# A change to a kernel

A Trainium2 kernel in raw Bass. Each change is traced through the code before it is run; then its result is given, and at the end why.

## The inputs

From the reference program:

~~~python
D_MODEL = 1024
BATCH = 1
SEQ = 512
DEPTH = 2
MIX_WIDTH = 2 * D_MODEL
RET_WIDTH = MIX_WIDTH // 4
SSD_WIDTH = MIX_WIDTH // 2
FOX_WIDTH = MIX_WIDTH // 4
RET_HEAD_DIM = 128
RET_HEADS = RET_WIDTH // RET_HEAD_DIM
SSD_HEAD_DIM = 64
SSD_HEADS = SSD_WIDTH // SSD_HEAD_DIM
SSD_GROUPS = 2
SSD_STATE = 128
CONV_K = 4
CONV_DIM = SSD_WIDTH + 2 * SSD_GROUPS * SSD_STATE
FOX_HEAD_DIM = 64
FOX_HEADS = FOX_WIDTH // FOX_HEAD_DIM
CHUNK = 128
Q_BLOCK = 128
ROPE_BASE = 10000.0
EPS = 1e-6
IN_SIZES = (RET_WIDTH, RET_WIDTH, RET_WIDTH, RET_WIDTH,
            CONV_DIM, SSD_HEADS, SSD_WIDTH,
            FOX_WIDTH, FOX_WIDTH, FOX_WIDTH, FOX_WIDTH,
            FOX_HEADS)
N_IN = sum(IN_SIZES)
IN_OFFSETS = tuple(int(v) for v in np.cumsum(IN_SIZES)[:-1])
D_MIX = D_MODEL
D_FF = 2816
NSA_HEADS = 8
NSA_KV_GROUPS = 2
NSA_HEAD_DIM = 64
NSA_GROUP_SIZE = NSA_HEADS // NSA_KV_GROUPS
NSA_OUT = NSA_HEADS * NSA_HEAD_DIM
NSA_KV_DIM = NSA_KV_GROUPS * NSA_HEAD_DIM
def setup_inputs(seed=0):
    out = dict(first_inputs(seed))
    for name, value in second_inputs(seed + 1).items():
        if name != "x":
            out[name + "_2"] = value
    return out
def setup_inputs(seed=0):
    import zlib
    import numpy as np
    out = dict(_drawn_inputs(seed))
    spreads = {}
    factors = {'norm_g': 5.457,
     'conv_b': 6.82,
     'd_skip': 114.6,
     'ssd_norm_g': 8.0,
     'b_forget': 3.563,
     'final_g': 2.686,
     'cmp_pe_2': 5.096,
     'gla_wa2_2': 3.189,
     'gla_ba_2': 8.0,
     'gla_norm_g_2': 7.535}
    for name, (base, spread) in spreads.items():
        noise = np.random.default_rng([zlib.crc32(name.encode()), seed]).standard_normal(out[name].shape)
        drawn = base * np.exp(spread * noise) if base else spread * noise
        out[name] = __import__('jax').numpy.asarray(drawn.astype(out[name].dtype))
    for name, factor in factors.items():
        out[name] = (out[name] * factor).astype(out[name].dtype)
    return out
~~~

## The kernel

This version passes the check below. Parts that the changes do not touch are left out, as marked.

~~~python
from collections import Counter
from contextlib import ExitStack
import numpy as np
import concourse.bass as bass
from concourse import mybir
from concourse.alu_op_type import AluOpType as ALU
F32 = mybir.dt.float32
F32R = mybir.dt.float32r
I32 = mybir.dt.int32
ACT = mybir.ActivationFunctionType
AX = mybir.AxisListType
P = 128
# ... lines 13 to 28 left out
FH, FD = 8, 64
# ... lines 30 to 52 left out
def split3(ap, a):
    return ap.rearrange("p (a b) -> p a b", a=a)
# ... lines 55 to 97 left out
def build(nc, dr, out):
    ctx = ExitStack()
    with ctx:
# ... lines 101 to 106 left out
        def sem(name):
            if stages:
                named[name] += 1
                s = stages[-1].stack.enter_context(nc.semaphore(f"{name}_of_{named[name]}"))
                stages[-1].sems.append(s)
                return s
            s = holder[0].enter_context(nc.semaphore(name))
            scope.append(s)
            return s
# ... lines 116 to 132 left out
        PS = ctx.enter_context(nc.psum_tensor("PS", [P, 8, 512], F32))
# ... lines 134 to 141 left out
        XS = xs_all[:, :].rearrange("p (a k t) -> p a k t", a=2, k=KD)
# ... lines 143 to 156 left out
        class Arena:
# ... lines 158 to 162 left out
            def take(self, n):
# ... lines 164 to 170 left out
            def link(ins):
                n[0] += 1
                ins.then_inc(s, 1)
                eng.wait_ge(s, n[0])
# ... lines 175 to 180 left out
        class Project:
# ... lines 182 to 221 left out
            def run(self, pe, j, part, between=None, ready=None):
                u, kind, c, m, ncols, kt = self.jobs[j]
                pe.wait_ge(self.stream.low, u + 1)
                if j >= 2 and j not in self.banks:
                    pe.wait_ge(self.evacuated, j - 1)
                w = [WP[:, self.stream.slot(u), a, 0:kt * ncols].rearrange("p (k n) -> p k n", k=kt) for a in range(2)]
                for k in range(kt):
                    if ready is not None:
                        pe.wait_ge(ready, k + 1)
                    if between and k in between:
                        between[k](pe)
                    for n, (a, b) in enumerate(((0, 0), (0, 1), (1, 0))):
                        start, stop = k == 0 and n == 0, k == kt - 1 and n == 2
                        if kind == "f":
                            last = pe.matmul(PS[0:m, self.bank(j), :], w[a][:, k, c:c + m], part(b, k),
                                             start=start, stop=stop)
                        else:
                            last = pe.matmul(PS[:, j % 2, 0:m], part(a, k)[:, c * P:(c + 1) * P], w[b][:, k, :],
                                             start=start, stop=stop)
                last.then_inc(self.projected, 1)
            def after(self, j, act):
                u = self.jobs[j][0] if j >= 0 else -1
                if j + 1 == len(self.jobs) or self.jobs[j + 1][0] != u:
                    self.stream.round(act, act.copy, RAW, WP, u + 1 + SLOTS)
        tokens = lambda a, k: XS[:, a, k, :]
# ... lines 247 to 304 left out
            def scalar(self, act):
                for s in range(1, self.steps):
                    self.exponential(act, s)
# ... lines 308 to 334 left out
        class PairedAttention:
# ... lines 336 to 375 left out
                last.then_inc(self.turned, 1)
            def weigh(self, pe, s):
                pe.wait_ge(self.copied[0], s + 1)
                pe.wait_ge(self.copied[1], s + 1)
                if s % 3 == 0 and s:
                    pe.wait_ge(self.taken, s // 3)
                for tile, i, at in self.tiles_of(s):
                    w, j, _ = self.place(tile)
                    for t in range(i + 1):
                        for b in range(2):
                            last = pe.matmul(PS[64 * b:64 * b + 64, 6, i * P:(i + 1) * P], self.vf(w, j // 2, t),
                                             self.pt[:, s % 2, b, at + t * P:at + (t + 1) * P],
                                             start=(t == 0), stop=(t == i))
                last.then_inc(self.weighted, 1)
            def tensor(self, pe, after):
                for s in range(self.steps):
                    self.turn(pe, s, 0)
                    self.turn(pe, s, 1)
                    if s + 2 < self.steps:
                        self.score(pe, s + 2)
                    if s >= 1:
                        self.weigh(pe, s - 1)
                    after(s)
                self.weigh(pe, self.steps - 1)
            def exponentials(self, act, s):
                done = 2 * self.before(s)
                for b in range(2):
                    for tile, i, at in self.tiles_of(s):
                        done += 1
                        n = (i + 1) * P
                        act.wait_ge(self.smax, done)
# ... lines 407 to 413 stand in the diff
                    if s >= 2:
                        act.wait_ge(self.weighted, s - 1)
                    act.copy(self.pt[:, s % 2, 1, 0:n], PS[:, 5, 0:n]).then_inc(self.copied[1], 1)
                for s in range(self.steps):
# ... lines 418 to 425 stand in the diff
                take(act, self.steps // 3 - 1)
            def vector(self, dve, after):
                def maximum(s):
                    dve.wait_ge(self.scored, s + 1)
                    if s >= 2:
                        dve.wait_ge(self.turned, 2 * (s - 1))
                    for b in range(2):
                        for tile, i, at in self.tiles_of(s):
                            n = (i + 1) * P
                            dve.tensor_tensor_reduce(self.p[:, s % 2, b, at:at + n], PS[:, 2 * (s % 2) + b, at:at + n],
                                                     const("causal")[:, T - n:T], -(HD ** -0.5), 3.0e38, ALU.add, ALU.min,
                                                     self.nm[:, 2 * tile + b:2 * tile + b + 1]).then_inc(self.smax, 1)
                def copy(s):
                    n = self.blocks(s) * P
                    dve.wait_ge(self.turned, 2 * s + 1)
                    if s >= 2:
                        dve.wait_ge(self.weighted, s - 1)
                    dve.tensor_copy(self.pt[:, s % 2, 0, 0:n], PS[:, 4, 0:n]).then_inc(self.copied[0], 1)
                maximum(0)
                for s in range(self.steps):
                    if s + 1 < self.steps:
                        maximum(s + 1)
                    copy(s)
                    after(s)
        COS, SIN = spec[:, C1N:C1N + T], spec[:, C1N + T:C1N + 2 * T]
        first = ExitStack()
        m_all = sb("m_all", 16 * T, stack=first)
        mod = sb("mod", 40, stack=first)
        small = sb("small", 516, stack=first)
        M = split3(m_all[:, :], 16)
        raw_mod = small[:, 500:516]
# ... lines 457 to 565 left out
            def scalar(self, act):
                n = self.norm
                for k in range(KD):
                    act.wait_ge(n.scaled, k + 1)
                    act.activation(XS[:, 0, k, :], self.tile(k), ACT.Identity,
                                   bias=msb[:, k:k + 1]).then_inc(n.high, 1)
# ... lines 572 to 580 left out
            def scalar(self, act):
                for k in range(KD):
                    act.wait_ge(self.norm.scaled, k + 1)
                    act.copy(XS[:, 0, k, :], X[:, k, :]).then_inc(self.high, 1)
# ... lines 585 to 627 left out
        class RetentionBuffers:
            def __init__(self):
                ar = Arena("retention", 15360)
                self.q4, self.k4, self.qd4 = (split3(ar.take(4 * T), 4) for _ in range(3))
                self.v4 = split3(ar.take(4 * T), 4)
                self.kd4 = ar.take(4 * 384).rearrange("p (h c d) -> p h c d", h=4, c=3)
                self.sT_ = ar.take(4 * T)
                self.S_ = ar.take(3 * T)
                self.rr_ = ar.take(4 * T)
                self.early, self.squares = ar.t[:, 0:6 * T], split3(ar.t[:, 6 * T:14 * T], KD)
                self.c_row, self.scratch = self.S_[:, 0:D], self.sT_[:, 0:D]
        gate_rows = lambda l, u: of_layer("w_gate", l * (NADA - NEARLY) + u)
        ada_rows = lambda l, u: of_layer("w_next", l * NEARLY + u)
        def dot_rows(dve, rows, scratch, c_row, dst, done, earlier):
            for n in range(2):
                if earlier + n:
                    dve.wait_ge(done, earlier + n)
                dve.tensor_tensor_reduce(scratch, rows[:, n * D:(n + 1) * D], c_row, 1.0, 0.0, ALU.mult, ALU.add,
                                         dst[:, n:n + 1]).then_inc(done, 1)
        def retention(block, l, streams, before, B, free):
            stream, projected, evacuated, proj, J = (streams.stream, streams.projected, streams.evacuated,
                                                     streams.proj, streams.J)
            s_gl = [sem(f"gate_loaded_{i}") for i in range(2)]
            s_gu = sem("gate_unit_used")
            s_rot = sem("rotated")
            s_gt = sem("gate_taken")
            s_qd = sem("q_decayed")
            s_kt = sem("k_turned")
            s_kd = sem("k_decayed")
            s_rs = sem("ret_scored")
            s_rd = sem("ret_scores_decayed")
            s_ds = sem("ret_state_products")
            s_st = sem("ret_state_ready")
            s_ro = sem("ret_output")
            s_rq = sem("ret_squared")
# ... lines 663 to 668 stand in the diff
            deck = spec[:, 1024:1028]
            q4, k4, qd4, v4, kd4 = B.q4, B.k4, B.qd4, B.v4, B.kd4
            sT, S = split3(B.sT_, 4), split3(B.S_, 3)
            raw, swp = split3(B.rr_[:, 0:2 * T], 2), split3(B.rr_[:, 2 * T:4 * T], 2)
            rr = M[:, 12:16, :]
            sq = q4
            gate = split3(m_all[:, 4 * T:12 * T], 2)
            jq, jg, jv = J["rq"], J["rg"], J["rv"]
            nj = J["dtf"]
            @block.sync
            def _(sp):
                sp.wait_ge(*free)
                for n in range(2):
                    sp.dma_start(gate[:, n, 0:UNIT], gate_rows(l, n)).then_inc(s_gl[n], 16)
                stream.send(sp, RAW, 4)
                for n in range(2, NADA - NEARLY):
                    sp.wait_ge(s_gu, 2 * (n - 1))
                    sp.dma_start(gate[:, n % 2, 0:UNIT], gate_rows(l, n)).then_inc(s_gl[n % 2], 16)
                    stream.send(sp, RAW, 4 + n - 1)
                stream.send(sp, RAW, streams.end_r + 2 * SLOTS)
            @block.gpsimd
            def _(pool):
                if not l:
                    pool.wait_ge(stream.low, 1)
                stream.lower(pool, RAW, WP, streams.end_r + SLOTS)
            @block.tensor
            def _(pe):
                proj.begin(pe, (0, 1), before)
                for j in range(2, nj):
                    proj.run(pe, j, tokens)
                for h in range(RH):
# ... lines 700 to 708 left out
                        pe.wait_ge(s_rd, c - 1)
                    for h in range(RH):
                        last = pe.matmul(PS[:, 6 + c % 2, h * P:(h + 1) * P], k4[:, h, c * P:(c + 1) * P],
                                         q4[:, h, c * P:(c + 1) * P], start=True, stop=True)
                    last.then_inc(s_rs, 1)
                pe.wait_ge(evacuated, nj)
                for c in range(NT - 1):
                    if c == 0:
                        pe.wait_ge(s_kd, RH)
                    if c >= 2:
                        pe.wait_ge(s_st, c - 1)
                    for h in range(RH):
                        last = pe.matmul(PS[:, 4 + c % 2, h * P:(h + 1) * P], kd4[:, h, c, :],
                                         v4[:, c, h * P:(h + 1) * P], start=True, stop=True)
                    last.then_inc(s_ds, 1)
                pe.wait_ge(s_qd, RH)
                for c in range(NT):
                    pe.wait_ge(s_rd, c + 1)
                    if c:
                        pe.wait_ge(s_st, c)
                    for h in range(RH):
                        o = PS[:, c, h * P:(h + 1) * P]
                        last = pe.matmul(o, v4[:, c, h * P:(h + 1) * P], sT[:, c, h * P:(h + 1) * P],
                                         start=True, stop=(c == 0))
                        if c:
                            last = pe.matmul(o, S[:, c - 1, h * P:(h + 1) * P],
                                             qd4[:, h, c * P:(c + 1) * P], start=False, stop=True)
                    last.then_inc(s_ro, 1)
                pe.wait_ge(s_rq, NT)
                for h in range(RH):
# ... lines 739 to 744 stand in the diff
                for j in range(nj):
                    if j:
                        proj.after(j - 1, act)
                    act.wait_ge(projected, j + 1)
                    b = PS[:, proj.bank(j), :]
                    if j < jg:
                        if j >= 2:
                            act.wait_ge(s_rot, j - 1)
                        act.copy(raw[:, j % 2, :], b)
                        act.copy(swp[0:64, j % 2, :], b[64:128, :])
                        act.copy(swp[64:128, j % 2, :], b[0:64, :]).then_inc(evacuated, 1)
                    elif j < jv:
                        act.activation(M[:, j - jg, :], b, ACT.Silu).then_inc(evacuated, 1)
                    else:
                        u, t = divmod(j - jv, NT)
                        act.copy(v4[:, t, u * UC:(u + 1) * UC], b[:, 0:UC]).then_inc(evacuated, 1)
                proj.after(nj - 1, act)
                for c in range(NT):
                    act.wait_ge(s_ro, c + 1)
                    act.activation(sq[:, :, c * P:(c + 1) * P], split3(PS[:, c, :], 4),
                                   ACT.Square).then_inc(s_rq, 1)
                for h in range(RH):
                    act.wait_ge(s_rn, h + 1)
                    act.activation(rr[:, h, :], PS[:, 4 + h, :], ACT.Sqrt, bias=EPS,
                                   scale=1.0 / P).then_inc(s_rr, 1)
            @block.vector
            def _(dve):
                link = chain(dve, s_rv)
                before.vector(dve)
                for j in range(8):
# ... lines 775 to 779 left out
                    if j < 4:
                        dve.wait_ge(s_rot, j + 1)
                        dve.tensor_tensor(split3(qd4[:, j, :], 4), split3(q4[:, j, :], 4),
                                          repeat(decq[:, j * P:(j + 1) * P], 4), ALU.mult).then_inc(s_qd, 1)
                    if j % 2:
                        n = j // 2
                        dve.wait_ge(s_gl[n % 2], 16 * (n // 2 + 1))
                        dot_rows(dve, gate[:, n % 2, :], B.scratch, B.c_row, msb[:, 16 + 2 * n:18 + 2 * n],
                                 s_gu, 2 * n)
                dve.wait_ge(s_gu, 2 * (NADA - NEARLY))
                dve.tensor_tensor(msb[:, 16:24], msb[:, 16:24], p1("b_ada")[:, 16:24], ALU.add).then_inc(s_gt, 1)
                dve.wait_ge(s_gt, 1)
                for h in range(RH):
                    dve.wait_ge(s_kt, h + 1)
                    dve.tensor_scalar(kd4[:, h, :, :], split3(PS[:, 4 + h % 2, 0:384], 3), deck[:, h:h + 1],
                                      None, ALU.mult).then_inc(s_kd, 1)
                for c in range(NT):
                    dve.wait_ge(s_rs, c + 1)
                    dve.tensor_tensor(sT[:, c, :], PS[:, 6 + c % 2, :], decayT, ALU.mult).then_inc(s_rd, 1)
                for c in range(NT - 1):
                    dve.wait_ge(s_ds, c + 1)
                    if c == 0:
                        dve.tensor_copy(S[:, 0, :], PS[:, 4, :]).then_inc(s_st, 1)
                        continue
                    dve.wait_ge(s_st, c)
                    for h in range(RH):
                        last = dve.scalar_tensor_tensor(
                            S[:, c, h * P:(h + 1) * P], S[:, c - 1, h * P:(h + 1) * P], decay_chunk[h],
                            PS[:, 4 + c % 2, h * P:(h + 1) * P], ALU.mult, ALU.add)
                    last.then_inc(s_st, 1)
# ... lines 810 to 816 stand in the diff
            nxt = l + 1 < DEPTH
            s_zm = sem("z_multiplied")
            s_par = sem("next_parameters_loaded")
            s_aug = sem("fox_bias_rows_loaded")
            s_fb = sem("fox_bias_rows_ready")
            s_ft = sem("fox_output_turned")
            s_fe = sem("fox_output_copied")
            s_nl = [sem(f"next_ada_loaded_{i}") for i in range(3)]
            s_nc, s_ns, s_nu = sem("c_row_loaded"), sem("c_row_activated"), sem("next_ada_used")
            parts = MixedParts()
            nb = lambda n: sem("ssd_" + n)
            s_dw, s_dr = nb("decays_stored"), [nb(f"decays_loaded_{i}") for i in range(2)]
            s_sv, s_ab, s_ex, s_w1, s_ln = (nb(x) for x in (
                "vector_step", "gate_magnitudes", "gate_exp", "gate_one_plus", "gate_log"))
            s_a, s_lf, s_sm, s_smt, s_ea = (nb(x) for x in (
                "steps_ready", "log_forget_ready", "cumulative_sums", "cumulative_sums_taken", "decays_ready"))
            s_al, s_cv, s_si, s_bt, s_btc = (nb(x) for x in (
                "a_exp", "convolved", "conv_activated", "b_turned", "b_turned_copied"))
            s_cb, s_cbm, s_xt, s_xtc, s_xd = (nb(x) for x in (
                "cb_products", "cb_masked", "x_turned", "x_turned_copied", "x_scaled"))
            s_sg, s_le, s_we, s_y, s_yt = (nb(x) for x in (
                "log_decay_ready", "decay_ready", "weights_ready", "y_products", "y_taken"))
            s_sd, s_ss2, s_xdd, s_q2, s_r2, s_yn = (nb(x) for x in (
                "state_products", "state_ready", "x_state_scaled", "y_squared", "y_rms", "y_normed"))
            s_tr, s_ev, s_nf = (nb(x) for x in ("y_turned", "y_turned_copied", "negated_copied"))
            s_pad = nb("conv_padding_zeroed")
            s_dt, s_rn2 = nb("steps_turned"), nb("retention_normed")
            s_yz = nb("y_gated")
            dtf = split3(small[:, 0:96], 4)
            mag = split3(small[:, 96:192], 4)
# ... lines 847 to 850 left out
            A_ = ar.take(16 * T)
# ... lines 852 to 861 left out
            fox_v_ = ar.take(4 * T)
            fox_v, fox_g = split3(fox_v_, 4), split3(ar.take(4 * T), 4)
            rows_of_c = ar.t[:, 11776:12800], ar.t[:, 9728:10752]
            xt_ = ar.take(NT * D)
# ... lines 866 to 879 left out
            jd, jb, jx, jv, jg, jz, jq, jk, je = (J[x] for x in ("dtf", "bc", "xs", "fv", "fg", "z", "fq", "fk", "out"))
# ... lines 881 to 885 left out
            att = Attention("fox", FH, q, lambda h: k[:, h, :],
# ... lines 887 to 896 left out
            def _(sp):
# ... lines 898 to 904 left out
                    sp.wait_ge(parts.low, 16)
                    for u in range(NEARLY):
                        if u >= 3:
                            sp.wait_ge(s_nu, 2 * (u - 2))
                        sp.dma_start(next_ada[:, u % 3, :], ada_rows(l + 1, u)).then_inc(s_nl[u % 3], 16)
                        stream.send(sp, RAW, streams.end_in + 2 * SLOTS + u + 1)
                else:
                    sp.dma_start(par[:, 0:KD], dr["final_g"]).then_inc(s_par, 16)
                    sp.dma_start(spec[:, 0:C2N], dr["c2"]).then_inc(s_par, 16)
                    stream.send(sp, RAW, n)
                for b in range(2):
                    sp.wait_ge(stream.low, n - 1 + b)
                    after.load_first(sp, b)
                sp.wait_ge(s_par, 16 if nxt else 32)
            @block.gpsimd
            def _(pool):
                pool.memset(pre[:, :, 0:3], 0.0).then_inc(s_pad, 1)
                stream.lower(pool, RAW, WP, streams.end_in + SLOTS)
                pool.wait_ge(projected, je)
                pool.wait_ge(s_rn2, 1)
                for k_ in range(12):
                    if k_ >= 4:
                        pool.wait_ge(s_ev, k_ - 3)
                    pool.tensor_copy(xs16[:, k_, :], M[:, k_, :]).then_inc(parts.high, 1)
                pool.wait_ge(att.scored, att.steps)
                for k_ in range(12):
                    pool.wait_ge(parts.high, k_ + 1)
                    pool.tensor_tensor(low16[:, k_, :], M[:, k_, :], xs16[:, k_, :].bitcast(F32),
                                       ALU.subtract).then_inc(parts.low, 1)
                stream.lower(pool, RAW, WP, len(stream.units))
                for b in range(2):
# ... lines 936 to 943 stand in the diff
                                        ident[0:24, 0:24])
                last.then_inc(s_dt, 1)
                for j in range(jb + 1, jx):
                    proj.run(pe, j, tokens)
                pe.wait_ge(s_a, 1)
                for c in range(NT):
                    pe.matmul(PS[:, 4, c * SH:(c + 1) * SH], triu, aa[:, c, :], start=True, stop=True)
                    pe.matmul(PS[:, 4, 64 + c * SH:64 + (c + 1) * SH], ones, aa[:, c, :], start=True, stop=True)
                for c in range(NT):
                    last = pe.matmul(PS[0:SH, 5, c * P:(c + 1) * P], aa[:, c, :], triu, start=True, stop=True)
                last.then_inc(s_sm, 1)
                pe.wait_ge(s_lf, 1)
                for c in range(NT):
                    for b in range(c + 1):
                        last = pe.matmul(PS[0:FH, 6, c * P:(c + 1) * P], lg[:, b, 16:24],
                                         triu if b == c else ones, start=(b == 0), stop=(b == c))
                last.then_inc(s_sm, 1)
                pe.wait_ge(s_si, 4)
                pe.wait_ge(s_smt, 3)
                for g in range(SG):
                    for c in range(NT - 1):
                        last = pe.transpose(PS[:, 4 + g, c * P:(c + 1) * P], bcf[:, g, c * P:(c + 1) * P], ident)
                    last.then_inc(s_bt, 1)
                for g in range(SG):
                    for c in range(NT):
                        last = pe.matmul(PS[:, 6 + g, c * P:(c + 1) * P], bcf[:, g, c * P:(c + 1) * P],
                                         bcf[:, 2 + g, c * P:(c + 1) * P], start=True, stop=True)
                    last.then_inc(s_cb, 1)
                def turn_x(n):
                    pe.wait_ge(s_si, 4 + n + 1)
# ... lines 974 to 981 left out
                for j in range(jx, jv + 2):
                    proj.run(pe, j, tokens)
# ... lines 984 to 1012 left out
                for s in range(8):
                    proj.run(pe, jv + 2 + 2 * s, tokens)
                    proj.run(pe, jv + 3 + 2 * s, tokens)
                    outputs(s)
                for j in range(jz + 2, jk):
                    proj.run(pe, j, tokens)
# ... lines 1019 to 1028 left out
                for n in range(2):
                    proj.run(pe, jk + n, tokens, {2 * i + 1: turn_y(4 * n + i) for i in range(4)})
                for j in range(jk + 2, je - 1):
                    proj.run(pe, j, tokens)
                def first_score(s):
                    def score(pe):
# ... lines 1035 to 1037 left out
                        att.score(pe, s)
                    return score
                proj.run(pe, je - 1, tokens, {3: first_score(0), 6: first_score(1)})
                pe.wait_ge(evacuated, je)
                att.tensor(pe)
# ... lines 1043 to 1046 left out
                pe.wait_ge(att.taken, 2)
# ... lines 1048 to 1052 left out
                for f in range(NT):
                    if f == 0:
                        pe.wait_ge(att.taken, NT)
# ... lines 1056 to 1072 left out
                for m in range(2, KD):
                    proj.run(pe, je + m, mixed_parts, {15: norm.first_sums} if m == KD - 1 else None)
                norm.last_sums(pe, je % 2)
            @block.scalar
            def _(act):
                def evacuate(j):
                    proj.after(j - 1, act)
                    act.wait_ge(projected, j + 1)
                    b = PS[:, j % 2, :]
                    if j < jb:
                        act.copy(dtfT, b[0:24, :]).then_inc(evacuated, 1)
                    elif j < jv:
                        n = j - jb
# ... lines 1086 to 1119 left out
                evacuate(jd)
                evacuate(jb)
# ... lines 1122 to 1126 left out
                for j in range(jb + 1, jx):
                    evacuate(j)
                    activate(j - jb - 1)
# ... lines 1130 to 1208 left out
                att.exponential(act, 0)
                evacuate(je - 1)
                proj.after(je - 1, act)
                att.scalar(act)
# ... lines 1213 to 1222 left out
                for m in range(KD):
                    proj.after(je + m, act)
# ... lines 1225 to 1227 left out
            def _(dve):
# ... lines 1229 to 1252 left out
                def convolve(n):
                    dve.wait_ge(evacuated, jb + n + 1)
# ... lines 1255 to 1347 left out
                def finish_gate(n):
                    g = split3(fox_g[:, tiles[n], :], FH)
                    dve.wait_ge(att.prob, 2 * FH * (n // 2 + 1))
                    link(dve.reciprocal(rinv[:, n % 2, :], att.of_tile(att.rs, n)))
                    link(dve.tensor_tensor(g, g, spread(rinv[:, n % 2, :], FD), ALU.mult))
                def finish_tile(n):
                    g = split3(fox_g[:, tiles[n], :], FH)
                    dve.wait_ge(att.weighted, 2 * FH * (n // 2 + 1))
                    dve.tensor_tensor(g, g, split3(PS[:, att.bank(tiles[n]), :], FH), ALU.mult).then_inc(att.taken, 1)
                    dve.wait_ge(att.taken, n + 1)
                att.vector(dve, finish_gate, finish_tile)
# ... lines 1359 to 1366 left out
                for m in range(KD):
                    j = je + m
                    if m == KD - 1:
                        for b in range(1):
                            dve.wait_ge(projected, je + 7 + b)
                            after.round_first(dve, b)
# ... lines 1373 to 1388 left out
                after.round_first(dve, 1)
# ... lines 1390 to 1543 left out
            def scalar(self, act, split=True):
                for k in range(KD):
                    act.wait_ge(self.moved, NORM["ready", k])
                    if split:
                        act.activation(XS[:, 0, k, :], X[:, k, :], ACT.Identity,
                                       bias=self.bias[:, k:k + 1]).then_inc(self.high, 1)
                    act.activation(X[:, k, :], X[:, k, :], ACT.Identity,
                                   bias=self.bias[:, k:k + 1]).then_inc(self.done, 1)
# ... lines 1552 to 1558 left out
        class FeedForward:
# ... lines 1560 to 1591 left out
            def build(self, block, before, after):
                ar = Arena(f"ffn{self.half}", 4 * T)
                hid = ar.parts(f"hidden_parts{self.half}", 2 * KF * T).rearrange("p (a k t) -> p a k t", a=2, k=KF)
                self.gs, self.pt = gs, pt = split3(ar.take(2 * T), 2), split3(ar.take(2 * T), 2)
# ... lines 1596 to 1600 left out
                def _(sp):
# ... lines 1602 to 1617 left out
                    if after:
                        for n in range(2):
                            sp.wait_ge(self.low, KF + 2 * KD - 1 + n)
                            after.load_first(sp, n)
                @block.gpsimd
                def _(pool):
# ... lines 1624 to 1630 left out
                    if after:
                        for n in range(2):
                            after.lower_first(pool, n)
# ... lines 1634 to 1701 left out
                def _(dve):
# ... lines 1703 to 1730 left out
                    def prepare(m, b):
# ... lines 1732 to 1734 left out
                        elif after:
                            dve.wait_ge(self.multiplied, v - 1)
                            after.round_first(dve, b)
                    ln.gather(dve, evacuate, lambda m: prepare(m, 0), lambda m: prepare(m, 1))
                return ln
        def mixer_streams(l, offset):
# ... lines 1741 to 1747 left out
            J = {}
# ... lines 1749 to 1769 left out
        def mix_tokens(block, l, streams, before, mixing):
# ... lines 1771 to 1778 left out
            def take(n):
                at[0] += n
                return room[:, at[0] - n:at[0]]
            q = split3(take(4 * T), 4)
            kd_ = take(4 * T).rearrange("p (w g t) -> p w g t", w=2, g=2)
            v = split3(take(1024), 4)
            pcs = take(1024)
            pc, glT = split3(pcs, 4), pcs[0:24, 0:T]
            pct = split3(take(1024), 2)
            vbd = split3(take(512), 2)
            kc_, sw = take(64), take(576)
            gl = split3(take(96), 4)
            nm = take(64)
            rs, cf = (take(64).rearrange("p (w i h) -> p w i h", w=2, i=4) for _ in range(2))
            mx, den, dcy = take(8), take(8), take(8)
            xg, mag, e1, one, lgt, gaT, gq, gk = (take(T) for _ in range(8))
            gv = split3(take(1024), 4)
            over = take(7104)
# ... lines 1797 to 1827 left out
            jc, jg, ja, jv, jk, jq, jw, ju, jr, jo = (J[x] for x in (
# ... lines 1829 to 1831 left out
            att = PairedAttention("nsa_pair", 2, q, kd_,
                                  lambda w, g, t: v[:, t, w * P + g * HD:w * P + (g + 1) * HD],
                                  (pair(0), pair(1), nm, None))
            def row_sum(s, h):
                w, j, i = att.place(s)
                return rs[:, w, i, 2 * j + h:2 * j + h + 1]
            att.rs = row_sum
# ... lines 1839 to 1888 left out
            def _(pe):
# ... lines 1890 to 1989 left out
                def each(f, *ns):
                    def run(pe):
                        for n in ns:
                            f(n)
                    return run
                proj.begin(pe, (jc, jc + 1), before)
                proj.run(pe, jg, tokens)
                proj.run(pe, jg + 1, tokens)
                compress(0)
                compress(1)
                proj.run(pe, ja, tokens)
                proj.run(pe, jv, tokens)
                gate_logits(pe)
                proj.run(pe, jv + 1, tokens)
                turn_gates(pe)
                proj.run(pe, jv + 2, tokens)
                proj.run(pe, jv + 3, tokens)
                compress_again(pe)
                proj.run(pe, jk, tokens)
                proj.run(pe, jk + 1, tokens)
                proj.run(pe, jq, tokens, {2: turn_keys, 5: each(scores, 0, 1)})
                proj.run(pe, jq + 1, tokens, {0: each(state_product, 0, 1), 3: each(weigh, 0), 6: each(scores, 2)})
                proj.run(pe, jq + 2, tokens, {0: each(state_product, 2, 3), 4: each(weigh, 1), 6: each(scores, 3)})
                proj.run(pe, jq + 3, tokens, {0: each(state_product, 4, 5), 4: each(weigh, 2)})
                proj.run(pe, jw, tokens, {0: each(state_product, 6), 4: each(weigh, 3)})
                proj.run(pe, jw + 1, tokens, {0: each(compressed_scores, 0)})
                proj.run(pe, jw + 2, tokens, {4: each(compressed_scores, 1)})
                proj.run(pe, jw + 3, tokens, {4: each(compressed_scores, 2)})
                proj.run(pe, ju, tokens, {2: each(compressed_scores, 3), 5: square_sums})
                proj.run(pe, ju + 1, tokens)
                proj.run(pe, jr, tokens, {4: each(turn_compressed, 0)})
                proj.run(pe, jr + 1, tokens, {0: each(turn_compressed, 1), 4: each(turn_compressed, 2)})
                pe.wait_ge(evacuated, jo)
                pe.wait_ge(s_iv, 4)
                for s in range(2):
                    att.score(pe, s)
# ... lines 2026 to 2039 left out
                def after(s):
                    if s in (3, 6):
                        t = s // 3 - 1
                        pe.wait_ge(s_pd, t + 1)
                        if t == 0:
                            pe.wait_ge(s_cf, NT)
                        else:
                            pe.wait_ge(s_pw, t)
                        pe.matmul(PS[:, 7, :], sw[:, 192 + t * P:192 + (t + 1) * P], M[:, 4 + t, :],
                                  start=True, stop=True).then_inc(s_pm, 1)
                    if s >= att.per + 3 and s - att.per - 3 < 4:
                        if s == att.per + 3:
                            pe.wait_ge(s_pw, 2)
                        spread_coefficients(0, s - att.per - 3)
                att.tensor(pe, after)
                for j in range(4):
                    spread_coefficients(1, j)
                proj.begin(pe, (jo, jo + 1), parts, order)
            @block.scalar
            def _(act):
                def evacuate(j):
                    proj.after(j - 1, act)
# ... lines 2062 to 2129 left out
                    act.copy(qbd[r, :, h, :], split3(qt[r, :], NGC)).then_inc(s_sc, 1)
                evacuate(jq)
                act.wait_ge(s_early, EARLY["k_turned"])
                act.copy(kdt, split3(PS[:, 5, :], 4)).then_inc(s_sc, 1)
                for j in range(jq + 1, ju):
                    evacuate(j)
                    if j >= jw + 2:
                        t = j - jw - 2
                        act.wait_ge(s_aw, NT)
                        for odd in range(2):
                            act.activation(chunks(sg[t], odd), gla_output(t, odd), ACT.Square).then_inc(s_s2, 1)
                        for odd in range(2):
                            act.activation(chunks(og[t], odd), gla_output(t, odd), ACT.Copy,
                                           scale=p2("gla_g")[:, t:t + 1]).then_inc(s_iv, 1)
                evacuate(ju)
                for i in range(2):
                    act.wait_ge(s_cd, i + 1)
                    act.activation(pc[:, i, :], pc[:, i, :], ACT.Exp, scale=HD ** -0.5).then_inc(s_ce, 1)
                evacuate(ju + 1)
                for i in range(2, 4):
                    act.wait_ge(s_cd, i + 1)
                    act.activation(pc[:, i, :], pc[:, i, :], ACT.Exp, scale=HD ** -0.5).then_inc(s_ce, 1)
                for t in range(2):
                    act.wait_ge(s_vr, t + 1)
                    act.activation(sg[t], PS[:, 4 + t, :], ACT.Sqrt, bias=EPS).then_inc(s_r, 1)
                evacuate(jr)
                for i in range(2):
                    act.wait_ge(s_ct, i + 1)
                    act.copy(pct[:, :, i * P:(i + 1) * P], split3(PS[:, 6 + i % 2, 0:256], 2)).then_inc(s_ctc, 1)
                evacuate(jr + 1)
# ... lines 2160 to 2165 stand in the diff
                    act.copy(M[:, j, :], PS[:, 6 + j % 2, :]).then_inc(s_cf, 1)
                def take_output(act, n):
                    w, j = divmod(n, 4)
                    act.wait_ge(att.weighted, 3 * (n + 1))
                    if w:
                        act.wait_ge(s_os, j + 1)
                    elif j == 0:
                        act.wait_ge(s_pd, 2)
                    act.copy(ow[:, j, :], PS[:, 6, :]).then_inc(att.taken, 1)
                    if n < 2:
                        act.wait_ge(s_pm, n + 1)
                        act.activation(M[:, 4 + n, :], PS[:, 7, :], ACT.Copy,
                                       scale=p2("pool_s")[:, n:n + 1]).then_inc(s_pw, 1)
                        if n:
                            act.wait_ge(s_fin, 8)
# ... lines 2181 to 2187 stand in the diff
            @block.vector
            def _(dve):
                link = chain(dve, s_v)
                before.vector(dve)
                dve.wait_ge(s_mw, 32)
                dve.wait_ge(evacuated, jg)
                z4 = lambda t: t.rearrange("p g (n l) -> p g n l", l=CS)[:, :, 0:NCMP]
                for n in range(2):
                    term = sw[:, 128 + CS * n:128 + CS * (n + 1)].unsqueeze(1).unsqueeze(1)
                    dve.tensor_tensor(z4(zp[:, n]), z4(zr[:, n]), term.broadcast_to([P, NG, NCMP, CS]),
                                      ALU.add).then_inc(s_dv, 1)
                dve.wait_ge(s_sc, SCALAR["biased"])
                dve.scalar_tensor_tensor(mag, xg, -1.0, xg, ALU.mult, ALU.max).then_inc(s_dv, 1)
                dve.wait_ge(s_early, EARLY["gates"])
                dve.tensor_copy(gl, split3(PS[:, 7, 0:96], 4)).then_inc(s_dv, 1)
                dve.wait_ge(s_sc, SCALAR["exp"])
                dve.tensor_scalar(one, e1, 1.0, None, ALU.add).then_inc(s_dv, 1)
                dve.wait_ge(s_dv, VECTOR["one_plus"])
                link(dve.scalar_tensor_tensor(mag, one, 1.0, e1, ALU.subtract, ALU.subtract))
                dve.wait_ge(s_sc, SCALAR["log"])
                link(dve.reciprocal(one, one))
                link(dve.tensor_tensor(mag, mag, one, ALU.mult))
                link(dve.tensor_tensor(lgt, lgt, mag, ALU.subtract))
                link(dve.scalar_tensor_tensor(xg, xg, 0.0, lgt, ALU.min, ALU.subtract))
                link(dve.tensor_scalar(xg, xg, 1.0 / 16.0, None, ALU.mult))
                dve.tensor_tensor_scan(b, const("reset", C2, spec), xg, 0.0, ALU.mult, ALU.add).then_inc(s_dv, 1)
                dve.wait_ge(s_dv, VECTOR["decay"])
                b3 = b.rearrange("p (c i) -> p c i", c=NGC)
                dve.tensor_tensor(split3(mag, NGC), spread(b3[:, :, GC - 1], GC), b3, ALU.subtract).then_inc(s_dv, 1)
                dve.wait_ge(s_sc, SCALAR["grown"])
                dve.scalar_tensor_tensor(qt, gq, GK ** -0.5, e1, ALU.mult, ALU.mult).then_inc(s_dv, 1)
# ... lines 2219 to 2274 left out
                def coefficients(w):
                    dve.wait_ge(att.prob, 2 * att.tiles * (w + 1))
                    link(dve.reciprocal(cf[:, w], rs[:, w]))
                    dve.tensor_tensor(cf[:, w], cf[:, w], gates[:, :, :, w + 1], ALU.mult).then_inc(s_cw, 1)
                def scale(w, j):
                    n = 4 * w + j
                    dve.wait_ge(s_cr, n + 1)
                    dve.wait_ge(att.taken, n + 1)
# ... lines 2283 to 2288 left out
                def after(s):
                    if s < 8:
                        t, c = divmod(s, NT)
                        at = slice(c * P, (c + 1) * P)
                        if c == 0:
                            dve.wait_ge(s_r, t + 1)
                            dve.wait_ge(s_iv, 2 * t + 2)
                        link(dve.reciprocal(sg[t][:, at], sg[t][:, at]))
                        link(dve.tensor_tensor(og[t][:, at], og[t][:, at], sg[t][:, at], ALU.mult))
                        dve.tensor_tensor(M[:, 6 + t, at], M[:, 6 + t, at], og[t][:, at], ALU.mult).then_inc(s_fin, 1)
                    if s == att.per + 1:
                        coefficients(0)
                    if s >= att.per + 3 and s - att.per - 3 < 4:
                        scale(0, s - att.per - 3)
                att.vector(dve, after)
# ... lines 2304 to 2312 left out
            def output(block, after):
                first = jo
# ... lines 2315 to 2317 left out
                def _(sp):
                    n = len(stream.units)
                    stream.send(sp, RAW, n)
                    for b in range(2):
                        sp.wait_ge(stream.low, n - 1 + b)
                        after.load_first(sp, b)
                @block.gpsimd
                def _(pool):
                    stream.lower(pool, RAW, WP, len(stream.units))
                    for b in range(2):
                        after.lower_first(pool, b)
                @block.tensor
                def _(pe):
                    for m in range(2, KD):
                        proj.run(pe, first + m, tokens, {KD - 1: ln.first_sums} if m == KD - 1 else None)
# ... lines 2333 to 2336 left out
                def _(act):
                    proj.after(first + 1, act)
                    ln.square(act, {3: lambda act: proj.after(first + 3, act)})
                @block.vector
                def _(dve):
# ... lines 2342 to 2345 left out
                    def prepare(m, b):
                        if m == KD - 1:
                            dve.wait_ge(projected, first + 6 + 2 * b)
                            after.round_first(dve, b)
# ... lines 2350 to 2520 left out
        for l in range(DEPTH):
            held.append(mixer_scope)
            last = l + 1 == DEPTH
            with nc.Block() as block:
# ... lines 2525 to 2531 left out
                if not last:
                    with scope_of_segment():
                        after = FeedForward(l + 1, 0, 0, sem("parameters2_loaded"))
                        norm = ffn.build(block, norm, after)
                        ffn = after
# ... lines 2537 to 2673 left out
~~~

## The check

Each version is built for the chip and then run in the instruction-level simulator with its race detector on. The run must end, and the outputs must be finite and agree with the reference within bounds. A version can fail by a data race, a semaphore race, a deadlock, NaN or inf, wrong values, a read of memory that it has not written, or a refusal by the build. The simulator fills memory that was never written with NaN and refuses most reads of bytes that still belong to an earlier tile.

## Change 1, to the kernel above

~~~diff
--- before.py
+++ after.py
@@ -407,7 +407,7 @@
                         act.activation(self.p[:, s % 2, b, at:at + n], self.p[:, s % 2, b, at:at + n], ACT.Exp,
                                        bias=self.nm[:, 2 * tile + b:2 * tile + b + 1], scale=-1.0,
                                        accum_out=self.rs(tile, b)).then_inc(self.prob, 1)
-            def scalar(self, act, take, between):
+            def scalar(self, act, take):
                 def copy(s):
                     n = self.blocks(s) * P
                     act.wait_ge(self.turned, 2 * s + 2)
@@ -418,8 +418,6 @@
                     if s:
                         self.exponentials(act, s)
                         copy(s - 1)
-                    if s == 2:
-                        between(act)
                     if s >= 2 and (s - 1) % 3 == 0:
                         take(act, (s - 1) // 3 - 1)
                 copy(self.steps - 1)
@@ -663,6 +661,7 @@
             s_rn = sem("ret_square_sum")
             s_rr = sem("ret_rms")
             s_rv = sem("ret_vector_step")
+            s_rg = sem("ret_output_gated")
             decay_chunk = [float((1.0 - 2.0 ** (-5.0 - h)) ** P) for h in range(RH)]
             decayT = spec[:, 0:512]
             decq = spec[:, 512:1024]
@@ -739,6 +738,10 @@
                     if h == 0:
                         pe.wait_ge(s_st, 3)
                     pe.matmul(PS[:, 4 + h, :], ones, sq[:, h, :], start=True, stop=True).then_inc(s_rn, 1)
+                if l:
+                    pe.wait_ge(s_rg, 2)
+                    proj.run(pe, nj, tokens)
+                    proj.run(pe, nj + 1, tokens)
             @block.scalar
             def _(act):
                 before.scalar(act)
@@ -810,7 +813,8 @@
                 for c in range(NT):
                     dve.wait_ge(s_rq, c + 1)
                     g = M[:, 0:4, c * P:(c + 1) * P]
-                    link(dve.tensor_tensor(g, split3(PS[:, c, :], 4), g, ALU.mult))
+                    dve.tensor_tensor(g, split3(PS[:, c, :], 4), g, ALU.mult).then_inc(s_rg, 1)
+                    dve.wait_ge(s_rg, c + 1)
         def scan_and_attend(block, l, streams, norm, after):
             stream, projected, evacuated, proj, J = (streams.stream, streams.projected, streams.evacuated,
                                                      streams.proj, streams.J)
@@ -936,8 +940,9 @@
                     after.lower_first(pool, b)
             @block.tensor
             def _(pe):
-                proj.run(pe, jd, tokens)
-                proj.run(pe, jb, tokens)
+                if l == 0:
+                    proj.run(pe, jd, tokens)
+                    proj.run(pe, jb, tokens)
                 pe.wait_ge(evacuated, jb)
                 for c in range(NT):
                     last = pe.transpose(PS[:, 7, c * 24:(c + 1) * 24], dtfT[:, c * P:(c + 1) * P],
@@ -2160,6 +2165,8 @@
                 for i in range(2, 4):
                     act.wait_ge(s_ct, i + 1)
                     act.copy(pct[:, :, i * P:(i + 1) * P], split3(PS[:, 6 + i % 2, 0:256], 2)).then_inc(s_ctc, 1)
+                    if i == 2:
+                        proj.after(jo - 1, act)
                 att.exponentials(act, 0)
                 for j in range(4):
                     act.wait_ge(s_co, j + 1)
@@ -2181,7 +2188,7 @@
                         act.wait_ge(s_pw, n + 1)
                         for k in order[1:4] if n else order[0:1]:
                             act.copy(XS[:, 0, k, :], M[:, k, :]).then_inc(parts.high, 1)
-                att.scalar(act, take_output, lambda act: proj.after(jo - 1, act))
+                att.scalar(act, take_output)
                 for j in range(4):
                     act.wait_ge(s_oe, j + 1)
                     act.copy(XS[:, 0, j, :], M[:, j, :]).then_inc(parts.high, 1)
~~~

### Trace

1. Hunks, in order.
 - `PairedAttention.scalar` loses the parameter `between` and the call at `s == 2`.
 - `retention` gains the semaphore `s_rg`.
 - Retention's tensor queue gains, for `l` nonzero, `pe.wait_ge(s_rg, 2)` and runs of jobs `nj` and `nj + 1`, which write two PSUM banks from WP and XS.
 - Retention's vector tail replaces `link(...)` (on `s_rv`) with an increment of `s_rg` and a wait.
 - `scan_and_attend` runs `jd` and `jb` only for `l == 0`.
 - The mixer's scalar queue calls `proj.after(jo - 1, act)` after the copy for `i == 2`. The call `att.scalar(act, take_output)` drops its lambda.

2. Signature. `def scalar(self, act, take)` has one printed caller for this class, `att.scalar(act, take_output)`. The other call, `att.scalar(act)` in `scan_and_attend`, belongs to `Attention`, whose own `scalar(self, act)` is printed. The arguments agree.

3. Are the moved jobs the same jobs? Retention has `nj = J["dtf"]`, and the scan takes `jd` and `jb` from `J["dtf"]` and `J["bc"]`. The scan's `n = j - jb` for `j >= jb`, with `j < jb` treated as dtf only (`b[0:24, :]`), goes with `pe.wait_ge(evacuated, jb)` before dtfT is transposed. That makes dtf the single job before `jb`, so `jb = nj + 1`. With DEPTH = 2, `l` is 0 or 1: for 0 the scan runs them, for 1 retention does. Each runs exactly once.

4. Which banks? The "f" branch writes `PS[0:m, self.bank(j), :]`. The scan's `evacuate` reads `PS[:, j % 2, :]` for these same jobs, unchanged, so the targets are banks 0 and 1, one each. Who still uses those banks at the end of retention?
 - PE wrote output chunk `c` into `PS[:, c, ...]`, c = 0..3.
 - ACT reads chunk c for Square and increments `s_rq`.
 - DVE reads chunk c for the gate multiply and now increments `s_rg`.

5. ACT's reads: the tensor queue already has `pe.wait_ge(s_rq, NT)` before the square sums, so all four Squares are complete when the new code is reached. DVE's reads: trip c = 0 raises `s_rg` to 1 after bank 0 is read, c = 1 raises it to 2 after bank 1, and c = 3 ends at 4. The DVE waits for `c + 1` after each, so the increments are strictly ordered, and 2 can only mean chunks 0 and 1. The increment sits on the reading instruction itself, and the Trainium skill's PSUM page says such an update fires on completion. Chunks 2 and 3 may still be read while PE writes banks 0 and 1; these are different banks, and the same page lets different banks be accessed together. ACT's Sqrt reads banks 4 to 7, also apart.

6. Does PE deadlock on `s_rg`? DVE's c = 1 needs `s_rq >= 2`, which needs `s_ro >= 2`, issued earlier on PE. The vector queue's earlier waits (`s_gu`, `s_kt`, `s_rs`, `s_ds` among them) are fed by PE, ACT, sync and DVE work that precedes the new lines. No cycle.

7. The waits inside `run`. For j = nj, unless listed in `self.banks`, PE needs `evacuated >= nj - 1`; for nj + 1 it needs `evacuated >= nj`. The tensor queue has already passed `pe.wait_ge(evacuated, nj)`. Neither evacuation of the moved jobs is needed inside retention, so ACT having none of them there does not block PE.

8. Are the weights present in that block? `run` needs `stream.low >= u + 1`. Retention's ACT ends projections with `proj.after(nj - 1, act)`, which rounds to `u + 1 + SLOTS`, and Pool lowers to `streams.end_r + SLOTS`. Retention's first `stream.send(sp, RAW, 4)` and last `end_r + 2 * SLOTS`, with the closing waits `n - 1 + b` for two raw buffers, fit SLOTS = 2; its definition is left out. The units of dtf and bc are then at most `end_r` and `end_r + 1`, both below `end_r + 2`. With one slot, the second unit would be missing in retention and PE would hang; the two-step prefetch counts point away from that.

9. Could a slot be overwritten too soon? The next rounds come from `proj.after(jd, act)` inside the scan's `evacuate(jb)`, after `evacuate(jd)` waited `projected >= jd + 1`. The increment still rides the last matmul. Tokens in XS come from `before`; the scan's later jobs read the same `tokens` (`jb + 1` to `jx`), so XS must survive past retention.

10. The scan for l = 1. PE starts at `pe.wait_ge(evacuated, jb)`. ACT's `evacuate(jd)` waits for `projected >= jd + 1`, already met by the earlier block, and reads bank `jd % 2`. Job `jb + 1` reuses that bank after `evacuated >= jb`, which is jd's evacuation. Nothing printed writes banks 0 or 1 before that. The streams' semaphores come from `streams`, already shared by both blocks and carrying counts across.

11. Removal of `link` for the gate multiply: `link` counted on `s_rv` and waited. The new wait on `s_rg` gives the same completion order on the DVE. `s_rv`'s counter lives in `chain`; its last counts simply do not occur, and no printed line waits for a fixed `s_rv` value. One more semaphore is taken in each call of `retention`; the total cannot be formed.

12. The moved `proj.after(jo - 1, act)`. It follows `evacuate(jr + 1)`, where ACT waited for `projected`; jo - 1 is taken to be jr + 1, consistent with `pe.wait_ge(evacuated, jo)` right after that run. Its unit's matmuls are therefore complete, and the WP slots it refills are free. The raw buffers for the next two units need only units already lowered, since projections consumed them. Could ACT stall there while PE waits for ACT? The third compressed copy's `s_ctc` increment precedes the call; the fourth waits for PE's `s_ct`. Sync's sends would have to await a later ACT event; those lines are left out, and no printed wait shows one. The call's amount of work is the same, so the stream counter matches later `after` calls.

13. Weighing. The riskiest access is the write of banks 0 and 1 at the end of retention. `pe.wait_ge(s_rg, 2)` together with `pe.wait_ge(s_rq, NT)` closes it. The residual risk is the slot count and hidden sync order in the mixer, either of which would hang. The forecast is a pass.

Verdict before the run: it passes the check (chance of passing: 86 in 100).

### Result

The version passed the check. It also gave the right result on a Trainium2 chip.

## Why change 1 passed

A near version failed with a data race:

~~~text
PsumBankConflict: PSUM bank conflict (core 0): PE WRITE(PS) and the earlier DVE READ(PS) both use PSUM bank 0, partitions 0-31, and nothing orders them: the earlier instruction is DVE instruction #512 and engine PE is only synchronized with DVE instructions through #511.
Prior Instruction I-6132 : DVE TensorTensor wait:S[ret_squared_of_2]>=1 out=[dt.float32@m_all_set:[[8192, 128], [512, 4], [1, 128]]] in=[dt.float32@PS_set:[[4096, 128], [1, 512]], dt.float32@m_all_set:[[8192, 128], [512, 4], [1, 128]]] op=AluOpType.mult  update:S[ret_vector_step_of_2]++1
[cut]
~~~

From that version to this one:

~~~diff
--- before.py
+++ after.py
@@ -662,4 +662,5 @@
             s_rr = sem("ret_rms")
             s_rv = sem("ret_vector_step")
+            s_rg = sem("ret_output_gated")
             decay_chunk = [float((1.0 - 2.0 ** (-5.0 - h)) ** P) for h in range(RH)]
             decayT = spec[:, 0:512]
@@ -739,4 +740,5 @@
                     pe.matmul(PS[:, 4 + h, :], ones, sq[:, h, :], start=True, stop=True).then_inc(s_rn, 1)
                 if l:
+                    pe.wait_ge(s_rg, 2)
                     proj.run(pe, nj, tokens)
                     proj.run(pe, nj + 1, tokens)
@@ -812,5 +814,6 @@
                     dve.wait_ge(s_rq, c + 1)
                     g = M[:, 0:4, c * P:(c + 1) * P]
-                    link(dve.tensor_tensor(g, split3(PS[:, c, :], 4), g, ALU.mult))
+                    dve.tensor_tensor(g, split3(PS[:, c, :], 4), g, ALU.mult).then_inc(s_rg, 1)
+                    dve.wait_ge(s_rg, c + 1)
         def scan_and_attend(block, l, streams, norm, after):
             stream, projected, evacuated, proj, J = (streams.stream, streams.projected, streams.evacuated,
~~~

The risk lies in moving the two projections for layer 1 to the end of retention's tensor queue. There, jobs `nj` and `nj + 1` write banks 0 and 1, which hold retention's output chunks 0 and 1. Two engines read those chunks: ACT for Square and DVE for `dve.tensor_tensor(g, split3(PS[:, c, :], 4), g, ALU.mult)`. `pe.wait_ge(s_rq, NT)`, already ahead of the square sums, covers ACT only. In this queue's added tail, `pe.wait_ge(s_rg, 2)` covers DVE: each multiply increments `s_rg` on the reading instruction, and the DVE waits `c + 1` after each, so 2 means banks 0 and 1 have been read.

The near version lacked that wait. Its multiply incremented only `ret_vector_step_of_2` through `link`. The message names exactly this pair: a PE write against DVE #512, a multiply waiting on `ret_squared_of_2>=1` (chunk 0), in bank 0, with PE synchronized only through #511. The rule is in the message and in the skill's PSUM page: accesses by two engines to one bank and quadrant must be ordered. Before the move, these jobs stood at the head of the scan's tensor code in `scan_and_attend`, outside retention's tensor queue; what separated the two blocks is not printed.

The trace in hindsight. The forecast was right. Steps 4 and 5 decided it: two readers of banks 0 and 1, `s_rq` for ACT and `s_rg` at 2 for DVE, which recount correctly (1 after chunk 0, 2 after chunk 1, 4 at the end). Step 8 rested on left-out lines for SLOTS and the units, step 9 on the unseen `round`, and step 12 on a guess that jo - 1 is jr + 1 and on unseen sync waits. The pass settles that the weights arrive and that the moved `proj.after(jo - 1, act)` causes no stall in this run; it does not show the value of SLOTS.

To carry over. When a matmul is moved earlier into PSUM banks that held another stage's output, list every engine that still reads those banks and find, on the tensor queue, a wait or a barrier that covers each reader's completion, since a wait on one reader does not cover the other unless that reader had itself waited for the other.
